# A change to a kernel

A Trainium2 kernel in raw Bass. Each change is traced through the code before it is run; then its result is given, and at the end why.

## The inputs

From the reference program:

~~~python
D_MODEL = 1024
BATCH = 1
SEQ = 256
DEPTH = 1
HEAD_DIM = 128
N_HEADS_MOBA = 8
N_HEADS_GDN = 8
MOBA_WIDTH = N_HEADS_MOBA * HEAD_DIM
GDN_WIDTH = N_HEADS_GDN * HEAD_DIM
MOBA_BLOCK = 256
MOBA_TOPK = 3
MOBA_Q_CHUNK = 32
GDN_CHUNK = 64
CONV_WIDTH = 4
ROPE_THETA = 10000.0
D_FF = -(-8 * D_MODEL // (3 * 256)) * 256
PLE_DIM = 256
EPS = 1e-6
IN_SIZES = (MOBA_WIDTH, MOBA_WIDTH, MOBA_WIDTH, 3 * GDN_WIDTH, GDN_WIDTH,
            N_HEADS_GDN, N_HEADS_GDN, D_MODEL, D_MODEL)
IN_SPLITS = tuple(int(s) for s in np.cumsum(IN_SIZES)[:-1])
IN_WIDTH = int(sum(IN_SIZES))
DEPTH_2 = 2
GRID_W = 64
CTX_LEN = 256
N_MOD = 6
SSD_HEADS = 16
SSD_HEAD_DIM = 64
SSD_INNER = SSD_HEADS * SSD_HEAD_DIM
SSD_GROUPS = 4
SSD_STATE = 128
SSD_CONV = 5
SSD_CHUNK = 128
SSD_BC = SSD_GROUPS * SSD_STATE
SSD_CONV_DIM = SSD_INNER + 2 * SSD_BC
SSD_STATE_COLS = SSD_CONV_DIM + 2 * SSD_HEADS
CF_CH = 1024
CF_KERNEL = 31
AB_IN = SSD_INNER + SSD_STATE_COLS + 2 * CF_CH
HG_HEADS = 8
def setup_inputs(seed=0):
    out = dict(first_inputs(seed))
    for name, value in second_inputs(seed + 1).items():
        if name != "x":
            out[name + "_2"] = value
    return out
def setup_inputs(seed=0):
    import zlib
    import numpy as np
    out = dict(_drawn_inputs(seed))
    spreads = {}
    factors = {'ctx_2': 4.794,
     'c_ctx_2': 3.672,
     'ssd_conv_b_2': 8.0,
     'ssd_d_2': 7.697,
     'ssd_norm_g_2': 3.192,
     'cf_dw_b_2': 8.0,
     'cf_ln_g_2': 4.587,
     'cf_ln_b_2': 27.106,
     'hg_lb_2': 21.544,
     'hg_norm_g_2': 3.378}
    for name, (base, spread) in spreads.items():
        noise = np.random.default_rng([zlib.crc32(name.encode()), seed]).standard_normal(out[name].shape)
        drawn = base * np.exp(spread * noise) if base else spread * noise
        out[name] = jnp.asarray(drawn.astype(out[name].dtype))
    for name, factor in factors.items():
        out[name] = (out[name] * factor).astype(out[name].dtype)
    return out
~~~

## The kernel

This version passes the check below. Parts that the changes do not touch are left out, as marked.

~~~python
from contextlib import ExitStack, contextmanager
import numpy as np
import concourse.bass as bass
from concourse import mybir
F32 = mybir.dt.float32
I32 = mybir.dt.int32
ALU = mybir.AluOpType
ACT = mybir.ActivationFunctionType
AX = mybir.AxisListType
P = 128
D = 1024
DC = D // P
# ... lines 13 to 18 left out
SLOTS = 6
WIDE = 256
SLOT = 2048
S_HEADS, S_HD, S_GROUPS = 16, 64, 4
EXPERTS = 16
CHOICES = 2
CAP = 64
# ... lines 26 to 32 left out
def constant_table():
# ... lines 34 to 71 left out
    c["before"] = np.tile((k[None, :] < k[:, None]).astype(f).reshape(1, 16), (P, 1))
# ... lines 73 to 93 left out
def vector_plan():
    pieces, cols, tile, row = [], {}, 0, 0
    for name, n in VECTORS:
        cols[name] = []
        done = 0
# ... lines 99 to 132 left out
            def _(pool):
                self.clear(pool)
# ... lines 135 to 137 left out
def stage(nc, *names):
    held = ExitStack()
    sems = [held.enter_context(nc.semaphore(f"{n}_{PAST.stages % 2}")) for n in names]
    with nc.Block() as block:
        @block.gpsimd
        def _(pool):
            PAST.clear(pool)
        yield (block, *sems)
    PAST.replace(held, sems)
class Feed:
    def __init__(self, nc, hold):
        self.buf = hold(nc.sbuf_tensor("weights", [P, SLOTS, SLOT], F32))
        self.loaded = [hold(nc.semaphore(f"weights_loaded{s}")) for s in range(SLOTS)]
        self.plans = []
# ... lines 152 to 157 stand in the diff
    def load(self, sp, src, shift=0):
        slot = self.issued % SLOTS
        k, n = src.shape[1], src.shape[2]
        dst = self.buf[:, slot, 0:k * n].rearrange("p (k n) -> p k n", k=k)
        sp.dma_start(dst, src).then_inc(self.loaded[slot], 16)
        self.issued += 1
# ... lines 164 to 167 left out
        k, n = shape
        return self.buf[:, slot, 0:k * n].rearrange("p (k n) -> p k n", k=k)
    def first(self, sp, units):
# ... lines 171 to 178 stand in the diff
                if before:
                    before(sp, 0, j)
                sp.wait_ge(matmuls_done, done[j - SLOTS])
                self.load(sp, source(0, j))
        else:
            with sp.Fori(0, iterations - 1) as i:
                for j in range(per):
                    if before:
                        before(sp, i + 1, j)
                    back = j + per - SLOTS
                    if back < per:
                        sp.wait_ge(matmuls_done, i * per_iteration + done[back])
                    else:
                        sp.wait_ge(matmuls_done, (i + 1) * per_iteration + done[back - per])
                    self.load(sp, source(i + 1, j))
# ... lines 194 to 205 stand in the diff
                self.load(sp, source(0, j))
class Kit:
    def __init__(self, nc, hold):
# ... lines 209 to 212 left out
        self.bank = [hold(nc.psum_tensor(f"bank{b}", [P, 512], F32)) for b in range(8)]
        self.feed = Feed(nc, hold)
# ... lines 215 to 229 left out
    def c(self, name, rows=P):
        at, n = CONST_AT[name]
        if name in FIRST_BLOCK_ONLY:
            return self.const_first[0:rows, at - KEPT_WORDS:at - KEPT_WORDS + n]
        return self.const[0:rows, at:at + n]
    def col(self, name, k=0):
        at = COLS[name][k]
        return self.vec[:, at:at + 1]
    def cols(self, name, k, n):
        at = COLS[name][k]
        assert COLS[name][k + n - 1] == at + n - 1
        return self.vec[:, at:at + n]
def turn(kit, groups):
    nc = kit.nc
    with stage(nc, "turned", "copied_v", "copied_a") as (block, turned, copied_v, copied_a):
# ... lines 245 to 256 left out
        def _(dve):
            for n, (sources, dst) in list(enumerate(groups))[0::2]:
                dve.wait_ge(turned, n + 1)
                total = sum(s.shape[0] for s in sources)
                src = kit.bank[n % 4][0:dst.shape[0], 0:total]
                if len(dst.shape) == 3:
                    src = src.rearrange("p (a b) -> p a b", a=dst.shape[1])
                dve.tensor_copy(dst, src).then_inc(copied_v, 1)
        @block.scalar
        def _(act):
            for n, (sources, dst) in list(enumerate(groups))[1::2]:
                act.wait_ge(turned, n + 1)
                total = sum(s.shape[0] for s in sources)
                src = kit.bank[n % 4][0:dst.shape[0], 0:total]
                if len(dst.shape) == 3:
                    src = src.rearrange("p (a b) -> p a b", a=dst.shape[1])
                act.copy(dst, src).then_inc(copied_a, 1)
# ... lines 274 to 312 left out
def rmsnorm(kit, x, parts, tiles=DC, width=D, loads=None, prepare=None, root_bank=1, tail=False, whole=None, by_vector_last=(3, 7)):
    nc = kit.nc
    T = x.shape[2]
# ... lines 316 to 329 left out
                def _(sp):
                    loads(sp)
# ... lines 332 to 399 left out
def project_programs(kit, x, ktiles, T, widths, evacuate):
    feed = kit.feed
    done, n = [], 0
# ... lines 403 to 427 left out
def project_steps(kit, x, ktiles, T, widths, banks):
    feed = kit.feed
    done, n = [], 0
# ... lines 431 to 433 left out
    bank = lambda n: kit.bank[banks[n % len(banks)]][:, 0:T]
# ... lines 435 to 449 left out
def project(kit, x, ktiles, T, widths, evacuate, engine="vector", before=None):
# ... lines 451 to 453 left out
        def _(sp):
            if before:
                before(sp)
            sync(sp, ready)
        @block.tensor
        def _(pe):
            tensor(pe, ready, evacuated)
        if engine == "vector":
            @block.vector
            def _(dve):
                drain(dve, ready, evacuated, step)
        else:
            @block.scalar
            def _(act):
                drain(act, ready, evacuated, step)
def project_loop(kit, x, T, iterations, evacuate, beside, norm):
    nc = kit.nc
    feed = kit.feed
    per = 2 * SLOTS
    with stage(nc, "tiles_ready", "evacuated", *norm.SIGNALS) as (block, ready, evacuated, *norm_signals):
        norm.bind(*norm_signals)
        @block.sync
        def _(sp):
            feed.run(sp, ready, [2 * (j + 1) for j in range(SLOTS)], per)
        @block.tensor
        def _(pe):
            with pe.Fori(0, iterations) as i:
                n = 0
                for j in range(SLOTS):
                    unit = feed.arrive(pe, (DC, WIDE), rounds=i)
                    for m in range(2):
                        pe.wait_ge(evacuated, i * per + n + 1)
# ... lines 486 to 494 left out
        def _(dve):
            dve.sem_inc(evacuated, 4)
            norm.vector(dve)
            with dve.Fori(0, iterations) as i:
                for n in range(per):
                    dve.wait_ge(ready, i * per + n + 1)
                    evacuate(dve, i, n, kit.bank[n % 4][:, 0:T]).then_inc(evacuated, 1)
        @block.scalar
        def _(act):
            beside(act)
def project_down(kit, x, T, unit_ktiles, evacuate, engine="vector", before=None):
    nc = kit.nc
    feed = kit.feed
    units = len(unit_ktiles)
    with stage(nc, "units_used", "evacuated", "step") as (block, used, evacuated, step):
        @block.sync
        def _(sp):
            if before:
                before(sp)
            feed.run(sp, used, [u + 1 for u in range(units - 1)] + [units - 1 + DC])
        @block.tensor
        def _(pe):
            at, total = 0, sum(unit_ktiles)
            for u, kt in enumerate(unit_ktiles):
                unit = feed.arrive(pe, (kt, D))
                for m in range(DC):
# ... lines 521 to 523 left out
                    if u == units - 1:
                        last.then_inc(used, 1)
                if u < units - 1:
                    last.then_inc(used, 1)
                at += kt
        def drain(eng):
            s = Signal(step)
            for m in range(DC):
                eng.wait_ge(used, units + m)
# ... lines 533 to 535 left out
            def _(dve):
                drain(dve)
        else:
            @block.scalar
            def _(act):
                drain(act)
# ... lines 542 to 549 left out
            def _(act):
                act.activation(r[:, 0, 0:1], kit.c("ones")[:, 0:1], ACT.Sqrt)
                for n in range(pairs):
                    act.activation(sq[:, n, :], x(n), ACT.Square).then_inc(squared, 1)
                for n in range(pairs):
                    act.wait_ge(mean_ready, n + 1)
                    act.activation(r[:, n, :], r[:, n, :], ACT.Sqrt).then_inc(root_ready, 1)
# ... lines 557 to 591 left out
def softplus(kit, x, out, n):
    nc = kit.nc
    with ExitStack() as mem:
# ... lines 595 to 597 left out
        with stage(nc, "a", "exp_ready", "one_plus", "log_ready", "v") as (block, a, exp_ready, one_plus, log_ready, vsem):
            @block.scalar
            def _(act):
                act.activation(e[:, :], x, ACT.Abs).then_inc(a, 1)
                act.wait_ge(a, 1)
                act.activation(e[:, :], e[:, :], ACT.Exp, scale=-1.0).then_inc(exp_ready, 1)
                act.wait_ge(one_plus, 1)
                act.activation(w[:, :], u[:, :], ACT.Ln).then_inc(log_ready, 1)
            @block.vector
            def _(dve):
                v = Signal(vsem)
                dve.wait_ge(exp_ready, 1)
# ... lines 610 to 616 left out
def rope(kit, qk):
    nc = kit.nc
    with ExitStack() as mem:
# ... lines 620 to 623 left out
        with stage(nc, "swapped", "bank_read", "v") as (block, swapped, bank_read, vsem):
            @block.tensor
            def _(pe):
                for n in range(8):
                    if n >= 2:
                        pe.wait_ge(bank_read, n - 1)
                    pe.matmul(kit.bank[n % 2][:, :], kit.c("rot"), qk[:, 2 * n:2 * n + 2, :].rearrange("p a b -> p (a b)"),
                              start=True, stop=True).then_inc(swapped, 1)
# ... lines 632 to 645 left out
def moba(kit, qkv, v_tok, y):
    nc = kit.nc
    scale = HD ** -0.5
    with ExitStack() as mem:
# ... lines 650 to 652 left out
        with stage(nc, "scored", "maxed", "exped", "normed", "pt_ready", "pt_copied", "y_ready", "y_copied", "v") as (
# ... lines 654 to 723 left out
            def _(act):
# ... lines 725 to 731 left out
                def copy_output(h):
                    act.wait_ge(y_ready, h + 1)
                    act.copy(y[:, h, :], kit.bank[4 + h % 2][:, 0:SEQ]).then_inc(y_copied, 1)
# ... lines 735 to 741 left out
def conv_and_norm_beside_project(kit, x, weight, heads, pre, projection, keep):
    nc = kit.nc
    sync, tensor, bank, tiles = projection
# ... lines 745 to 747 left out
    with ExitStack() as mem:
# ... lines 749 to 751 left out
        with stage(nc, "tiles_ready", "evacuated", "conv_ready", "finished", "squared", "summed", "mean_ready", "root_ready",
# ... lines 753 to 755 left out
            def _(sp):
                sync(sp, ready)
            @block.tensor
            def _(pe):
                def total(p):
# ... lines 761 to 763 left out
                    pe.matmul(kit.bank[4 + p % 2][:, :], kit.c("ones"), sq[:, p % 2, :], start=True, stop=True).then_inc(summed, 1)
# ... lines 765 to 822 left out
def attention_beside_project(kit, qkv, vt, y, projection, finish):
    nc = kit.nc
    scale = HD ** -0.5
    sync, tensor, bank, tiles = projection
    SWAPS, GROUPS = 8, 4
    swap_of = lambda n: (n % 2) * 4 + n // 2
    with ExitStack() as mem:
# ... lines 830 to 836 left out
        with stage(nc, "tiles_ready", "evacuated", "swapped", "swap_read", "rotated", "v_turned", "v_copied", "scored", "maxed", "exped",
# ... lines 838 to 844 left out
            def _(sp):
                sync(sp, ready)
# ... lines 847 to 950 left out
            def _(act):
# ... lines 952 to 956 left out
                def copy_output(h):
                    act.wait_ge(y_ready, h + 1)
                    act.copy(y[:, h, :], kit.bank[4 + h % 2][:, 0:SEQ]).then_inc(y_copied, 1)
                for n in range(tiles):
                    act.wait_ge(ready, n + 1)
                    finish(act, n, bank(n)).then_inc(evacuated, 1)
                    if n >= 4 and n % 2 == 0 and n // 2 - 2 < HEADS:
# ... lines 964 to 970 stand in the diff
    for k in range(DC):
        for g in range(4):
            last = pe.matmul(bank[32 * g:32 * g + 32, at:at + P], kit.cond[:, k, :],
                             units[g // 2][:, k, (g % 2) * P:(g % 2 + 1) * P], start=k == 0, stop=k == DC - 1)
            if k == DC - 1 and g in (1, 3):
                last.then_inc(used, 1)
def gdn_scalars(kit, u, w_ba, bias, alog, mem):
# ... lines 978 to 981 left out
    sums = kit.bank[1][:, 0:16].rearrange("p (t n) -> p t n", t=2)
    totals = kit.bank[1][:, 16:24]
    cond, staged, chunks = kit.cond, kit.staged, MOD_CHUNKS[0]
    e, one, ln = [mem.enter_context(kit.sb(n, [P, 2, HEADS])) for n in ("sp_e", "sp_u", "sp_w")]
    with stage(nc, "cond_zeroed", "cond_ready", "used", "drained", "ba_ready", "beta_ready", "raw_ready", "abs_ready", "e_ready", "one_plus", "log_ready",
               "g_ready", "sums_ready", "copied", "exp_ready", "v") as (
            block, cond_zeroed, cond_ready, used, drained, ba_ready, beta_ready, raw_ready, abs_ready, e_ready, one_plus, log_ready, g_ready, sums_ready,
            copied, exp_ready, vsem):
        @block.sync
        def _(sp):
            kit.feed.run(sp, used, [j + 1 for j in range(2 * len(chunks))])
        @block.tensor
        def _(pe):
            kit.wait_small(pe)
            for t in range(2):
                for k in range(DC):
                    last = pe.matmul(b0[:, t, :], u[:, k, t * P:(t + 1) * P], w_ba[:, k, :], start=k == 0, stop=k == DC - 1)
# ... lines 999 to 1010 stand in the diff
            act.activation(cond[:, :, 0], kit.cols("c_ctx_2", 0, 8), ACT.Silu).then_inc(cond_ready, 1)
            act.activation(cond[:, :, 1], kit.cols("c_2", 0, 8), ACT.Silu).then_inc(cond_ready, 1)
            act.wait_ge(ba_ready, 1)
# ... lines 1014 to 1016 left out
            act.wait_ge(abs_ready, 1)
            act.activation(e[:, :, :], e[:, :, :], ACT.Exp, scale=-1.0).then_inc(e_ready, 1)
# ... lines 1019 to 1031 stand in the diff
            dve.memset(cond[:, :, :], 0.0).then_inc(cond_zeroed, 1)
            kit.wait_small(dve)
            dve.wait_ge(beta_ready, 1)
# ... lines 1035 to 1043 left out
            dve.scalar_tensor_tensor(g[:, :, :], raw[:, :, :], -1.0, alog[:, :].unsqueeze(1).broadcast_to([P, 2, 8]),
                                     ALU.mult, ALU.mult).then_inc(g_ready, 1)
            dve.wait_ge(sums_ready, 1)
            v.link(dve, dve.tensor_copy(gc[:, :, :], sums))
            dve.tensor_tensor(kdec[:, 0, :], totals, gc[:, 0, :], ALU.subtract).then_inc(copied, 1)
# ... lines 1049 to 1055 stand in the diff
    kT = lambda h, t: qkv[:, 8 + h0 + h, t * P:(t + 1) * P]
    q4 = lambda t: qkv[:, h0:h0 + 4, t * P:(t + 1) * P]
    k4 = lambda t: qkv[:, 8 + h0:12 + h0, t * P:(t + 1) * P]
    v1 = lambda h, t: qkv[:, 16 + h0 + h, t * P:(t + 1) * P]
    four = lambda ap: ap.rearrange("p (h n) -> p h n", h=4)
    with ExitStack() as mem:
        new = lambda name, n: mem.enter_context(kit.sb(name, [P, n, 4, P]))
        ktok, vtok = new("k_tok", 2), new("v_tok4", 2)
        at, attn = new("a_t", 2), new("attn_t", 2)
        flat = lambda ap: ap.rearrange("p h n -> p (h n)")
        turn(kit, [([kT(h, t) for h in range(4)], flat(ktok[:, t])) for t in range(2)]
             + [([v1(h, t) for h in range(4)], flat(vtok[:, t])) for t in range(2)])
        with ExitStack() as mem2:
# ... lines 1069 to 1076 stand in the diff
                        for h in range(4):
                            pe.matmul(kit.bank[t][:, h * P:(h + 1) * P], g[:, t, h0 + h:h0 + h + 1].broadcast_to([P, P]),
                                      kit.c("tri_f"), start=True, stop=True)
                        for h in range(4):
                            last = pe.matmul(kit.bank[2 + t][:, h * P:(h + 1) * P],
                                             beta[:, t, h0 + h:h0 + h + 1].broadcast_to([P, P]), kit.c("ident"),
                                             start=True, stop=True)
                        last.then_inc(rows_ready, 1)
# ... lines 1085 to 1087 left out
                    for t in range(2):
                        pe.wait_ge(kb_ready, t + 1)
                        for h in range(4):
# ... lines 1091 to 1096 stand in the diff
                    for t in range(2):
                        dve.wait_ge(rows_ready, t + 1)
                        for h in range(4):
                            ins = dve.scalar_tensor_tensor(dec[:, t, h, :], kit.bank[t][:, h * P:(h + 1) * P],
                                                           gc[:, t, h0 + h:h0 + h + 1], kit.c("neg_f"), ALU.subtract, ALU.add)
                            ins.then_inc(args_ready, 1)
                        dve.tensor_tensor(kb[:, t], k4(t), four(kit.bank[2 + t][:, :]), ALU.mult).then_inc(kb_ready, 1)
                        col = (lambda s: s[:, t, h0:h0 + 4].unsqueeze(2).broadcast_to([P, 4, P]))
                        v.by(dve.tensor_tensor(vtok[:, t], vtok[:, t], col(beta), ALU.mult))
                        v.by(dve.tensor_tensor(ktok[:, t], ktok[:, t], col(kdec if t == 0 else kbe), ALU.mult))
                    dve.wait_ge(exp_ready, 2)
                    v.by(dve.tensor_tensor(qe[:, 0], q4(1), eg[:, 0], ALU.mult))
                    dve.wait_ge(exp_ready, 3)
                    for t in range(2):
                        dve.wait_ge(products_ready, t + 1)
# ... lines 1112 to 1114 left out
                def _(act):
                    act.wait_ge(args_ready, 4)
                    act.activation(dec[:, 0], dec[:, 0], ACT.Exp).then_inc(exp_ready, 1)
# ... lines 1118 to 1123 stand in the diff
                block, masked, p_ready, p_copied, ed_ready, e_done, d_done, mod_used, mod_drained):
            bank_of = lambda b: kit.bank[6 + (b // 4 - chunks[0] // 4)]
            @block.sync
            def _(sp):
                kit.feed.run(sp, mod_used, [j + 1 for j in range(2 * len(chunks))])
            @block.tensor
            def _(pe):
                def below(level, t):
# ... lines 1132 to 1134 left out
                        pe.wait_ge(p_copied, n - 1)
                        pe.wait_ge(d_done, n - 1)
                    for h in range(4):
# ... lines 1138 to 1148 stand in the diff
                    if level in (3, 5) and later:
                        b = later.pop(0)
                        modulation_chunk(kit, pe, mod_used, b, bank_of(b))
# ... lines 1152 to 1174 left out
            def _(act):
                for level in range(7):
                    for t in range(2):
# ... lines 1178 to 1181 left out
                        act.copy(pm[:, t], four(kit.bank[t][:, :])).then_inc(p_copied, 1)
                act.wait_ge(mod_used, 2 * len(chunks))
                for q in sorted({b // 4 for b in chunks}):
                    at = [(b % 4) * P for b in chunks if b // 4 == q]
                    act.copy(kit.staged[:, q, at[0]:at[-1] + P], bank_of(4 * q)[:, at[0]:at[-1] + P]).then_inc(mod_drained, 1)
# ... lines 1187 to 1203 left out
        with stage(nc, "u_ready", "w_ready", "s_ready", "n_ready", "o_ready", "a_copied", "v_copied") as (
# ... lines 1205 to 1231 left out
            def _(act):
                act.wait_ge(u_ready, 1)
                act.copy(vn0, four(kit.bank[0][:, :])).then_inc(a_copied, 1)
                act.wait_ge(n_ready, 1)
                act.copy(vn1, four(kit.bank[3][:, :])).then_inc(a_copied, 1)
                act.wait_ge(o_ready, 1)
                act.copy(out[:, h0:h0 + 2, :], kit.bank[4][:, :].rearrange("p (a b) -> p a b", a=2)).then_inc(a_copied, 1)
            @block.vector
            def _(dve):
                dve.wait_ge(w_ready, 1)
                dve.tensor_scalar(nw, four(kit.bank[1][:, :]), -1.0, None, ALU.mult).then_inc(v_copied, 1)
                dve.wait_ge(s_ready, 1)
                dve.tensor_copy(s1, four(kit.bank[2][:, :])).then_inc(v_copied, 1)
                dve.wait_ge(o_ready, 1)
                dve.tensor_copy(out[:, h0 + 2:h0 + 4, :], kit.bank[5][:, :].rearrange("p (a b) -> p a b", a=2)).then_inc(v_copied, 1)
def gated_hidden(kit, x, T, widths, hidden, zero, norm):
    nc = kit.nc
    feed = kit.feed
    done, m = [], 0
# ... lines 1251 to 1259 left out
            def _(pool):
                pool.memset(zero, 0.0).then_inc(zeroed, 1)
                pool.wait_ge(zeroed, 1)
                for r in range(MOST_ROWS // P):
                    pool.dma_start(kit.token_rows[r * P:(r + 1) * P, :], zero).then_inc(kit.rows_zeroed, 16)
                pool.wait_ge(kit.rows_zeroed, 16 * (MOST_ROWS // P))
            @block.sync
            def _(sp):
                feed.run(sp, pair_ready, done)
# ... lines 1269 to 1286 left out
            def _(act):
                for n in range(done[-1]):
                    act.wait_ge(pair_ready, n + 1)
                    if n >= 2:
                        act.wait_ge(hidden_ready, n - 1)
                    act.activation(sg[:, n % 2, :], kit.bank[n % 2][:, 0:T], ACT.Silu).then_inc(silu_ready, 1)
            @block.vector
            def _(dve):
                norm.vector(dve)
                for n in range(done[-1]):
                    dve.wait_ge(silu_ready, n + 1)
                    dve.tensor_tensor(hidden[:, n, :], sg[:, n % 2, :], kit.bank[2 + n % 2][:, 0:T], ALU.mult).then_inc(hidden_ready, 1)
# ... lines 1299 to 1311 left out
        def _(sp):
            sp.dma_start(kit.const[:, 0:FIRST_CONST], const[:, 0:FIRST_CONST]).then_inc(const_loaded, 16)
            sp.dma_start(x[:, :, :], inp["x"][0].rearrange("(t p) d -> p t d", p=P)).then_inc(x_loaded, 16)
            kit.feed.first(sp, range(2))
            sp.wait_ge(const_loaded, 16)
            sp.wait_ge(x_loaded, 16)
        @block.vector
        def _(dve):
            dve.memset(rows[:, :, :], 0.0).then_inc(rows_zeroed, 1)
        @block.scalar
        def _(act):
            act.wait_ge(rows_zeroed, 1)
            act.dma_start(rows[row:row + count, tile, :], rows_of(name, inp[name])[first:first + count]).then_inc(gain_loaded, 16)
            act.wait_ge(gain_loaded, 16)
# ... lines 1326 to 1353 left out
            def _(act):
                act.dma_start(raw[:, :, :], src.rearrange("(t p) d -> p t d", p=P)).then_inc(loaded, 16)
                act.wait_ge(loaded, 16)
        turn(kit, [([raw[:, t, (c + j) * P:(c + j + 1) * P] for j in range(2) for t in range(2)], out(c))
                   for c in range(0, tiles, 2)])
def vector_only(kit, program):
    with stage(kit.nc, "v") as (block, vsem):
        @block.vector
        def _(dve):
            program(dve, Signal(vsem))
def first_block(kit, inp, h, mem0, zg, rest, rest_turned):
    nc = kit.nc
    pair = lambda ap: ap.rearrange("p a b -> p (a b)")
    with ExitStack() as mem:
# ... lines 1368 to 1372 left out
        ob = new("o_b", DC)
        with ExitStack() as m2:
            qkv = m2.enter_context(kit.sb("qkv_b", [P, 24, SEQ]))
            project_loop(kit, ux, SEQ, 2, lambda e, i, n, ps: e.tensor_scalar(
                qkv[:, bass.ds(i * 12 + n, 1), :].rearrange("p a b -> p (a b)"), ps, 1.0, None, ALU.mult), rest[1], norm)
            rest_turned()
            with ExitStack() as m3:
                qkv_a = m3.enter_context(kit.sb("qkv_a", [P, 24, SEQ]))
                conv_and_norm_beside_project(kit, qkv, lambda tap, c: kit.col("conv_w", tap * 24 + c),
                                             lambda p: pair(qkv[:, 2 * p:2 * p + 2, :]), [HD ** -0.5] * 4 + [1.0] * 4,
                                             project_steps(kit, ux, DC, SEQ, [WIDE] * 13, (0, 1, 2, 3)),
                                             lambda act, n, ps: act.copy(qkv_a[:, n, :], ps) if n < 24 else act.activation(zg[:, n - 24, :], ps, ACT.Silu))
                vt = m3.enter_context(kit.sb("v_tokens", [P, 2, D]))
                attention_beside_project(kit, qkv_a, vt, ya, project_steps(kit, ux, DC, SEQ, [WIDE] * 11, (6, 7)),
                                         lambda act, n, ps: act.activation(zg[:, n + 2, :], ps, ACT.Silu if n < 6 else ACT.Sigmoid))
# ... lines 1388 to 1394 stand in the diff
            merged = m2.enter_context(kit.sb("merged", [P, DC, SEQ]))
            tmp = m2.enter_context(kit.sb("gated_b", [P, 2, SEQ]))
            project(kit, lambda k: ya[:, k, :], DC, SEQ, [WIDE] * 4,
# ... lines 1398 to 1401 left out
            project(kit, lambda k: ob[:, k, :], DC, SEQ, [WIDE] * 4, add_b)
# ... lines 1403 to 1405 left out
        with ExitStack() as m2:
            hidden = m2.enter_context(kit.sb("ffn_hidden", [P, FF_TILES, SEQ]))
            gated_hidden(kit, ux, SEQ, [WIDE] * 11, hidden, ob[:, 0:4, :].rearrange("p c t -> p (c t)"), norm)
            project_down(kit, lambda k: hidden[:, k, :], SEQ, [2] * 11, lambda e, s, m, ps: e.tensor_copy(ya[:, m, :], ps))
        rmsnorm(kit, ya, [(slice(0, SEQ), lambda c: h[:, c, :], lambda c: kit.col("ln_post_ffn", c), None, lambda c: h[:, c, :])])
        with ExitStack() as m2:
            pt = m2.enter_context(kit.sb("p_turned", [P, 2, SEQ]))
            load_turned(kit, inp["p"][0, 0], lambda c: pair(pt[:, c:c + 2, :]), 2, "p")
            project(kit, lambda k: pt[:, k, :], 2, SEQ, [1024], lambda e, s, n, ps: e.tensor_copy(ob[:, n, :], ps))
            rmsnorm(kit, ob, [(slice(0, SEQ), lambda c: ya[:, c, :], lambda c: kit.col("ln_ple", c), None, None)])
# ... lines 1416 to 1431 left out
    for chunks in MOD_CHUNKS:
# ... lines 1433 to 1442 left out
AB_Z, AB_XBC, AB_DT, AB_V, AB_G, AB_END = 0, 1024, 3072, 3104, 4128, 5152
# ... lines 1444 to 1452 left out
    rows, at = (4 * P, 4 * P * (j // 2)) if j < 4 else (2 * P, 2 * P * (j - 4))
# ... lines 1454 to 1456 left out
def plan_second(feed, inp):
# ... lines 1458 to 1460 left out
    units = even_units(ab, kpn(inp["mod_w_2"][1]))
# ... lines 1462 to 1471 left out
def modulation_columns(kit, staged, mod, layer):
    base = kit.cols("mod_b_2", layer * 48, 48).rearrange("p (q b g) -> p q b g", q=3, g=4)
    with stage(kit.nc, "turned", "v") as (block, turned, vsem):
        @block.tensor
        def _(pe):
            for q in range(3):
                for b in range(4):
                    last = pe.transpose(kit.bank[q][:, b * P:(b + 1) * P], staged[:, q, b * P:(b + 1) * P], kit.c("ident"))
                last.then_inc(turned, 1)
        @block.vector
        def _(dve):
            for q in range(3):
                dve.wait_ge(turned, q + 1)
                for who in range(2):
                    dve.tensor_tensor(mod[:, 16 * q:16 * q + 16, who].rearrange("p (b g) -> p b g", g=4),
                                      kit.bank[q][:, :].rearrange("p (b g n) -> p b g n", b=4, g=4)[:, :, :, who], base[:, q], ALU.add).then_inc(vsem, 1)
# ... lines 1488 to 1502 left out
def even_units(ab, mod_w):
    units = [ab[:, :, base + WIDE * j:base + WIDE * (j + 1)] for j in range(4) for base in (AB_G, AB_V)]
    for i in range(EVEN_PAIRS):
        at = AB_XBC + WIDE * i if i < 8 else AB_Z + WIDE * (i - 8)
        units += [ab[:, :, at:at + WIDE]] + [mod_w[:, :, WIDE * j:WIDE * (j + 1)] for j in (2 * i, 2 * i + 1)]
    return units
def even_projections(kit, hn, line, xbc, z, acc, cond, mod, norm):
    nc = kit.nc
    feed = kit.feed
# ... lines 1512 to 1529 left out
    with ExitStack() as mem:
        sg = mem.enter_context(kit.sb("gate_sigmoid", [P, 3, T2]))
        conv31 = mem.enter_context(kit.sb("conv31_sum", [P, DC, (GRID_W + PAD) * ROWS + LAT_AT]))
        staged = mem.enter_context(kit.sb("mod_staged", [P, 512]))
# ... lines 1534 to 1537 left out
        with stage(nc, "made", "freed_a", "freed_v", "conv31_ready", "conv_ready", "finished", "staged_copied", "turned", "summed", "mean_ready",
# ... lines 1539 to 1544 left out
            def _(pool):
                pool.memset(line[:, :, :], 0.0).then_inc(line_zeroed, 1)
            @block.sync
            def _(sp):
                feed.run(sp, made_sem, released)
            @block.tensor
            def _(pe):
# ... lines 1552 to 1568 left out
                def modulate(b):
                    units = [feed.arrive(pe, (DC, WIDE)) for _ in range(2)]
# ... lines 1571 to 1609 left out
            def _(dve):
# ... lines 1611 to 1642 left out
                base = kit.cols("mod_b_2", 48, 48).rearrange("p (q b g) -> p q b g", q=3, g=4)
# ... lines 1644 to 1689 left out
            def _(act):
# ... lines 1691 to 1700 left out
                for i in range(EVEN_PAIRS):
                    for m in (2 * i, 2 * i + 1):
                        act.wait_ge(made_sem, made.after(("side", m)))
                        if m < 16:
                            act.copy(xbc[:, m, :], side_tile(m)[:, :]).then_inc(freed_a, 1)
                        else:
                            act.activation(z[:, m - 16, :], side_tile(m)[:, :], ACT.Silu).then_inc(freed_a, 1)
                    if i % 4 == 3:
# ... lines 1709 to 1711 left out
                        act.copy(staged[:, :], kit.bank[4 + i // 4][:, :]).then_inc(staged_copied, 1)
# ... lines 1713 to 1728 left out
def ssd(kit, inp, hn, xbc, z, out, spare):
    nc = kit.nc
    NT = T2 // P
    with ExitStack() as mem:
        y = hn.rearrange("p c t -> p (c t)").rearrange("p (t d) -> p t d", t=NT)
        with ExitStack() as m2:
# ... lines 1735 to 1741 left out
            with ExitStack() as m3:
# ... lines 1743 to 1759 left out
                    def _(act):
                        kit.wait_small(act)
                        act.activation(alog[:, :], alog[:, :], ACT.Exp).then_inc(a_ready, 1)
                    @block.vector
                    def _(dve):
                        dve.wait_ge(quartered, 1)
                        dve.tensor_copy(quarters[:, :], kit.bank[1][:, :]).then_inc(quarters_copied, 1)
                        dve.wait_ge(dt_ready, 1)
                        dve.tensor_tensor(dt[:, :, :], pdt, bias[:, :].unsqueeze(1).broadcast_to([P, NT, 32]), ALU.add).then_inc(vsem, 1)
                softplus(kit, flat(dt[:, :, :]), flat(dt[:, :, :]), NT * 32)
                with stage(nc, "la_ready", "sums_ready", "copied", "finished", "v") as (block, la_ready, sums_ready, copied, finished, vsem):
# ... lines 1771 to 1773 left out
                    def _(dve):
# ... lines 1775 to 1777 left out
                        dve.wait_ge(sums_ready, 1)
# ... lines 1779 to 1784 left out
                    def _(pe):
                        pe.wait_ge(la_ready, 1)
                        pe.matmul(flat(pt), kit.c("ones"), flat(la[:, :, :]), start=True, stop=True)
                        for t in range(NT):
                            pe.matmul(ps[:, t, 0:16], kit.c("tri_f"), la[:, t, 0:16], start=True, stop=True)
                            last = pe.matmul(ps[:, t, 16:32], kit.c("tri_r"), la[:, t, 16:32], start=True, stop=True)
                        last.then_inc(sums_ready, 1)
                    @block.scalar
                    def _(act):
                        act.wait_ge(copied, 1)
                        act.activation(eac[:, :, :], acum[:, :, :], ACT.Exp).then_inc(finished, 1)
                        act.activation(toend[:, :, :], toend[:, :, :], ACT.Exp).then_inc(finished, 1)
                        act.activation(etot[:, :, :], etot[:, :, :], ACT.Exp).then_inc(finished, 1)
            by_head = lambda ap: ap.rearrange("p (h q) -> p h q", q=S_HD)
            spread = lambda ap, n: ap.unsqueeze(2).broadcast_to([P, n, S_HD])
            with ExitStack() as m3:
# ... lines 1801 to 1803 left out
                with stage(nc, "cb_ready", "cb_copied", "rows_ready", "args_ready", "exp_ready", "m_ready", "xdt_ready",
# ... lines 1805 to 1808 left out
                    def _(pe):
                        def prepare(q):
# ... lines 1811 to 1815 left out
                            for d in range(2):
                                if q >= 2:
                                    pe.wait_ge(args_ready, 2 * (q - 2) + d + 1)
# ... lines 1819 to 1823 left out
                                last.then_inc(rows_ready, 1)
# ... lines 1825 to 1840 left out
                    def _(dve):
                        def args(q):
                            t, g = steps[q]
                            for d in range(2):
                                dve.wait_ge(rows_ready, 2 * q + d + 1)
# ... lines 1846 to 1851 left out
                                ins.then_inc(args_ready, 1)
                        args(0)
                        for q, (t, g) in enumerate(steps):
# ... lines 1855 to 1861 left out
                            for d in range(2):
                                dve.wait_ge(exp_ready, 2 * q + d + 1)
# ... lines 1864 to 1868 left out
                    def _(act):
                        def exps(q):
# ... lines 1871 to 1873 left out
                            act.copy(cb[:, q % 2, :], kit.bank[q % 2][:, 0:P]).then_inc(cb_copied, 1)
# ... lines 1875 to 1952 left out
def even_output(kit, y, xbc, z, so, cf, residual, loads):
    nc = kit.nc
    feed = kit.feed
    FOURTH = T2 // 4
    tiles, HALF = 2 * DC, DC // 2
    with ExitStack() as mem:
        sq = mem.enter_context(kit.sb("squares", [P, DC, T2]))
        rstd = mem.enter_context(kit.sb("rstd", [P, FOURTH]))
        with stage(nc, "turned", "skipped", "gated", "squared", "summed", "mean_ready", "root_ready", "inverted", "spread", "scaled", "ready", "evacuated", "v") as (
# ... lines 1962 to 1965 left out
            def _(sp):
                sp.wait_ge(gated, DC)
                loads(sp)
                feed.run(sp, ready, [2 * j + 2 for j in range(tiles // 2)])
            @block.tensor
            def _(pe):
# ... lines 1972 to 1986 left out
                def sums():
# ... lines 1988 to 2012 left out
            def _(act):
                act.activation(rstd[:, 0:1], kit.c("ones")[:, 0:1], ACT.Sqrt)
                for c in range(DC):
                    act.wait_ge(gated, c + 1)
                    act.activation(sq[:, c, :], so[:, c, :], ACT.Square).then_inc(squared, 1)
                act.wait_ge(mean_ready, 1)
                act.activation(rstd[:, :], rstd[:, :], ACT.Sqrt).then_inc(root_ready, 1)
# ... lines 2020 to 2050 left out
def route(kit, inp, hn, T, share, tokens, places_of, over_rows, norm):
    nc = kit.nc
    NT = T // P
    with ExitStack() as mem:
# ... lines 2055 to 2073 left out
            v.by(dve.tensor_tensor(ge[:, 0:G], ge[:, 0:G], table("before"), ALU.mult))
# ... lines 2075 to 2103 left out
            def _(act):
                norm.scalar(act)
                act.wait_ge(scored, 1)
                act.activation(score[:, :, :], ps, ACT.Sigmoid).then_inc(sigmoid_ready, 1)
                for n, (t, c) in enumerate(groups):
                    act.wait_ge(turned, n + 1)
                    act.copy(tokens[:, t, c * P:(c + 4) * P], kit.bank[2 + n % 4][:, :]).then_inc(copied, 1)
# ... lines 2111 to 2132 left out
        with stage(nc, "counted", "v") as (block, counted, vsem):
            before = kit.bank[0][:, 0:NT * 16].rearrange("p (t n) -> p t n", t=NT)
# ... lines 2135 to 2137 left out
            def _(pe):
                for t in range(NT):
                    last = pe.matmul(total, kit.c("ones"), chosen[:, t, :], start=t == 0, stop=t == NT - 1)
                for t in range(NT):
                    for s in range(t + 1):
                        last = pe.matmul(before[:, t, :], kit.c("ones") if s < t else kit.c("tri_f"), chosen[:, s, :], start=s == 0, stop=s == t)
                last.then_inc(counted, 1)
# ... lines 2145 to 2158 left out
                v.by(dve.tensor_tensor_scan(upto[:, :], kit.c("ones")[:, 0:16], start[:, :], 0.0, ALU.mult, ALU.add))
# ... lines 2160 to 2181 left out
def experts(kit, T, table, share, tokens, add, inp, layer, places_of, ahead, spare):
    nc = kit.nc
    feed = kit.feed
# ... lines 2185 to 2188 left out
    weights, places, start, upto, _, _, _ = share
    most = EXPERTS + max(1, (CHOICES * T - 1) // CAP)
# ... lines 2191 to 2236 left out
            def _(pool):
                pool.wait_ge(kit.rows_zeroed, 16 * (MOST_ROWS // P))
                for which_row in range(2):
                    for t in range(NT):
                        pool.indirect_dma_start(rows[:, :], bass.IndirectOffsetOnAxis(ap=places_of[:, which_row, t:t + 1], axis=0),
                                                tokens[:, t, :], None).then_inc(rows_written, 16)
# ... lines 2243 to 2439 left out
    feed = kit.feed
# ... lines 2441 to 2746 left out
def hgrn2(kit, x2, hn, out, norm):
    nc = kit.nc
    feed = kit.feed
    C = 64
    NCH = SEQ // C
# ... lines 2752 to 2754 left out
    with ExitStack() as mem:
# ... lines 2756 to 2772 left out
        chunks = lambda ap: ap.rearrange("p (c t) -> p c t", c=NCH)
        with stage(nc, "tile_ready", "evacuated", "shifted", "lower_exp", "f_ready", "log_ready", "rel_ready", "exp_ready",
# ... lines 2775 to 2788 left out
            def _(sp):
                feed.run(sp, tile_ready, [4, 8, 12, 16])
                feed.run(sp, tile_ready, [VBLOCKS + 6 * j + n for j in range(4) for n in (4, 5, 6)]
                         + [VBLOCKS + 24 + 2 * j for j in range(1, 5)])
            @block.vector
            def _(dve):
# ... lines 2795 to 2815 left out
                def sums(n):
# ... lines 2817 to 2963 left out
            def _(pe):
# ... lines 2965 to 2977 left out
                units = {}
# ... lines 2979 to 3130 left out
            def _(sp):
                sp.dma_start(out_dram[0].rearrange("(t p) d -> p t d", p=P), rows[:, :, :]).then_inc(stored, 16)
                sp.wait_ge(stored, 16)
def build(nc, inp, const, out):
    with ExitStack() as mem:
        kit = Kit(nc, mem.enter_context)
# ... lines 3137 to 3149 left out
        kit.small = {name: tensor for name, (tensor, _) in small.items()}
        x2 = mem.enter_context(kit.sb("x_both", [P, DC, 2 * SEQ]))
        h = x2[:, :, SEQ:2 * SEQ]
        kit.cond = mem.enter_context(kit.sb("cond", [P, DC, 32]))
        kit.mod = mem.enter_context(kit.sb("mod", [P, 48, 2]))
# ... lines 3155 to 3188 left out
~~~

## The check

Each version is built for the chip and then run in the instruction-level simulator with its race detector on. The run must end, and the outputs must be finite and agree with the reference within bounds. A version can fail by a data race, a semaphore race, a deadlock, NaN or inf, wrong values, a read of memory that it has not written, or a refusal by the build. The simulator fills memory that was never written with NaN and refuses most reads of bytes that still belong to an earlier tile.

## Change 1, to the kernel above

~~~diff
--- before.py
+++ after.py
@@ -152,6 +152,7 @@
         self.at = 0
         self.issued = 0
         self.taken = 0
+        self.left = SLOTS
     def plan(self, iterations, per, source):
         assert iterations == 1 or per % SLOTS == 0
         self.plans.append((iterations, per, source))
@@ -171,8 +172,10 @@
         _, per, source = self.plans[0]
         for j in units:
             self.load(sp, source(0, j))
-    def run(self, sp, matmuls_done, done, per_iteration=0, before=None):
+    def run(self, sp, matmuls_done, done, per_iteration=0, before=None, most_ahead=SLOTS):
         iterations, per, source = self.plans[self.at]
+        for j in range(self.left, min(SLOTS, per)):
+            self.load(sp, source(0, j))
         base = self.issued - min(SLOTS, per)
         if iterations == 1:
             for j in range(SLOTS, per):
@@ -194,12 +197,14 @@
             self.issued += per * (iterations - 2)
         def used_up(back):
             sp.wait_ge(matmuls_done, (back // per) * per_iteration + done[back % per])
-        self.run_ahead(sp, self.issued - base, used_up)
-    def run_ahead(self, sp, units, used_up):
+        self.run_ahead(sp, self.issued - base, used_up, most_ahead)
+    def run_ahead(self, sp, units, used_up, most=SLOTS):
         self.at += 1
+        self.left = SLOTS
         if self.at < len(self.plans):
             _, per, source = self.plans[self.at]
-            for j in range(min(SLOTS, per)):
+            self.left = min(SLOTS, per, most)
+            for j in range(self.left):
                 if units + j >= SLOTS:
                     assert units + j - SLOTS < units
                     used_up(units + j - SLOTS)
@@ -964,7 +969,7 @@
                         exps(n // 2 - 2)
                     if n >= 7 and n % 2 == 1 and (n - 7) // 2 < HEADS:
                         copy_output((n - 7) // 2)
-MOD_CHUNKS = ((0, 1, 2, 3, 4), (5, 6, 7, 8), (9, 10, 11))
+MOD_CHUNKS = ((0, 1), (2, 3), (4, 5, 6), (7, 8), (9, 10, 11))
 def modulation_chunk(kit, pe, used, b, bank):
     units = [kit.feed.arrive(pe, (DC, WIDE)) for _ in range(2)]
     at = (b % 4) * P
@@ -999,12 +1004,11 @@
             last.then_inc(ba_ready, 1)
             pe.wait_ge(cond_ready, 2)
             for b in chunks:
-                if b == chunks[-1]:
-                    pe.wait_ge(g_ready, 1)
-                    pe.matmul(totals, kit.c("ones"), g[:, 0, :], start=True, stop=True)
-                    pe.matmul(sums[:, 0, :], kit.c("tri_f"), g[:, 0, :], start=True, stop=True)
-                    pe.matmul(sums[:, 1, :], kit.c("tri_f"), g[:, 1, :], start=True, stop=True).then_inc(sums_ready, 1)
-                modulation_chunk(kit, pe, used, b, kit.bank[4 + b // 4])
+                modulation_chunk(kit, pe, used, b, kit.bank[4])
+            pe.wait_ge(g_ready, 1)
+            pe.matmul(totals, kit.c("ones"), g[:, 0, :], start=True, stop=True)
+            pe.matmul(sums[:, 0, :], kit.c("tri_f"), g[:, 0, :], start=True, stop=True)
+            pe.matmul(sums[:, 1, :], kit.c("tri_f"), g[:, 1, :], start=True, stop=True).then_inc(sums_ready, 1)
         @block.scalar
         def _(act):
             act.wait_ge(cond_zeroed, 1)
@@ -1019,13 +1023,11 @@
             act.activation(alog[:, :], alog[:, :], ACT.Exp).then_inc(e_ready, 1)
             act.wait_ge(one_plus, 1)
             act.activation(ln[:, :, :], one[:, :, :], ACT.Ln).then_inc(log_ready, 1)
+            act.wait_ge(used, 2 * len(chunks))
+            act.copy(staged[:, 0, 0:2 * P], kit.bank[4][:, 0:2 * P]).then_inc(drained, 1)
             act.wait_ge(copied, 1)
             act.activation(egc[:, :, :], gc[:, :, :], ACT.Exp).then_inc(exp_ready, 1)
             act.activation(kdec[:, 0, :], kdec[:, 0, :], ACT.Exp).then_inc(exp_ready, 1)
-            act.wait_ge(used, 8)
-            act.copy(staged[:, 0, :], kit.bank[4][:, :]).then_inc(drained, 1)
-            act.wait_ge(used, 10)
-            act.copy(staged[:, 1, 0:P], kit.bank[5][:, 0:P]).then_inc(drained, 1)
         @block.vector
         def _(dve):
             v = Signal(vsem)
@@ -1049,7 +1051,7 @@
             dve.wait_ge(exp_ready, 1)
             v.by(dve.tensor_tensor(kbe[:, :, :], beta[:, :, :], egc[:, :, :], ALU.mult))
     return beta, g, gc, kbe, kdec
-def gdn_group(kit, h0, qkv, scal, out, chunks):
+def gdn_group(kit, h0, qkv, scal, out, first_chunks, chunks):
     nc = kit.nc
     beta, g, gc, kbe, kdec = scal
     qT = lambda h, t: qkv[:, h0 + h, t * P:(t + 1) * P]
@@ -1069,8 +1071,12 @@
             new2 = lambda name, n: mem2.enter_context(kit.sb(name, [P, n, 4, P]))
             qe = new("q_decayed", 1)
             dec, kb, eg = new2("decay_t", 2), new2("k_beta_t", 2), new2("exp_rows", 1)
-            with stage(nc, "rows_ready", "args_ready", "exp_ready", "kb_ready", "products_ready", "v", "qe_sem") as (
-                    block, rows_ready, args_ready, exp_ready, kb_ready, products_ready, vsem, qe_sem):
+            with stage(nc, "rows_ready", "args_ready", "exp_ready", "kb_ready", "products_ready", "v", "mod_used", "mod_drained") as (
+                    block, rows_ready, args_ready, exp_ready, kb_ready, products_ready, vsem, mod_used, mod_drained):
+                first_bank_of = lambda b: kit.bank[2 + b - first_chunks[0]]
+                @block.sync
+                def _(sp):
+                    kit.feed.run(sp, mod_used, [j + 1 for j in range(2 * len(first_chunks))], most_ahead=SLOTS - 2 * len(first_chunks))
                 @block.tensor
                 def _(pe):
                     for t in range(2):
@@ -1091,6 +1097,8 @@
                             last = pe.matmul(kit.bank[6 + t][:, h * P:(h + 1) * P], kT(h, t), kb[:, t, h, :],
                                              start=True, stop=True)
                         last.then_inc(products_ready, 1)
+                    for b in first_chunks:
+                        modulation_chunk(kit, pe, mod_used, b, first_bank_of(b))
                 @block.vector
                 def _(dve):
                     v = Signal(vsem)
@@ -1118,6 +1126,10 @@
                     act.wait_ge(args_ready, 8)
                     act.activation(eg[:, 0], four(kit.bank[1][:, :]), ACT.Exp).then_inc(exp_ready, 1)
                     act.activation(dec[:, 1], dec[:, 1], ACT.Exp).then_inc(exp_ready, 1)
+                    for b in first_chunks:
+                        act.wait_ge(mod_used, 2 * (b - first_chunks[0]) + 2)
+                        at = b % 4 * P
+                        act.copy(kit.staged[:, b // 4, at:at + P], first_bank_of(b)[:, at:at + P]).then_inc(mod_drained, 1)
         e, d, pm, am = new("inverse_t", 2), new("inverse", 2), new("below", 2), new("a_joined", 2)
         bcast = lambda name: kit.c(name).unsqueeze(1).broadcast_to([P, 4, P])
         with stage(nc, "masked", "p_ready", "p_copied", "ed_ready", "e_done", "d_done", "mod_used", "mod_drained") as (
@@ -1138,11 +1150,10 @@
                         rhs = d[:, t, h, :] if level else kit.c("ident")
                         last = pe.matmul(kit.bank[t][:, h * P:(h + 1) * P], am[:, t, h, :], rhs, start=True, stop=True)
                     last.then_inc(p_ready, 1)
-                for b in chunks[0:2]:
-                    modulation_chunk(kit, pe, mod_used, b, bank_of(b))
+                modulation_chunk(kit, pe, mod_used, chunks[0], bank_of(chunks[0]))
                 below(0, 0)
                 below(0, 1)
-                later = list(chunks[2:])
+                later = list(chunks[1:])
                 for level in range(1, 7):
                     for t in range(2):
                         below(level, t)
@@ -1388,7 +1399,7 @@
             kit.staged = m2.enter_context(kit.sb("mod_staged", [P, 3, 512]))
             scal = gdn_scalars(kit, u, kit.small["w_ba"], kit.small["dt_bias"], kit.small["a_log"], m2)
             for h0 in (0, 4):
-                gdn_group(kit, h0, qkv, scal, ob, MOD_CHUNKS[1 + h0 // 4])
+                gdn_group(kit, h0, qkv, scal, ob, *MOD_CHUNKS[1 + h0 // 2:3 + h0 // 2])
             modulation_columns(kit, kit.staged, kit.mod, 0)
         gated_head_norm(kit, lambda n: pair(ob[:, 2 * n:2 * n + 2, :]), lambda n: pair(zg[:, 2 * n:2 * n + 2, :]), 4, kit.col("gdn_norm"))
         with ExitStack() as m2:
~~~

### Trace

1. Hunks in order.
- `Feed.__init__` gains `self.left = SLOTS`.
- `run` gains `most_ahead` and loads units `range(self.left, min(SLOTS, per))` first. `run_ahead` caps its prefetch at `most` and stores the count in `left`.
- `MOD_CHUNKS` becomes five tuples of 2, 2, 3, 2 and 3 chunks.
- `gdn_scalars`, PE: all chunks go to bank 4, and the `totals`/`sums` matmuls on bank 1 move after them.
- `gdn_scalars`, Act: one copy of `bank[4][:, 0:2P]` after `used` 4 moves ahead of the `copied` wait.
- `gdn_group` takes `first_chunks`. Its first stage drops `qe_sem`, gains `mod_used`/`mod_drained`, a sync program, modulation in banks 2 and 3, and Act copies into `kit.staged`.
- The second stage runs `chunks[0]` first and the rest at levels 3 and 5.
- The caller passes `*MOD_CHUNKS[1 + h0 // 2:3 + h0 // 2]`.

2. Do plans and consumers line up? `for chunks in MOD_CHUNKS:` builds the plans; its body is left out. At two units a chunk, the runs pass `done` lists of 4, 4, 6, 4, 6. `gdn_scalars` takes `MOD_CHUNKS[0]`. For h0=0 the slice is [1:3], giving (2,3) and (4,5,6). For h0=4 it is [3:5], giving (7,8) and (9,10,11). Consumption follows the tuple order.

3. Feed arithmetic, with plan 0's first unit numbered a and unit u in slot u mod 6. In `gdn_scalars`, a..a+3 are already loaded, since the plan before it ran with the default cap: `left` = 4 and `range(4, 4)` is empty. `base = issued - 4`, so `units` = 4. The next plan has per 4: j=0 and 1 give 4 and 5, below 6, so a+4 and a+5 load at once into slots last held by a-2 and a-1, units of an earlier stage. For j=2 and 3, `used_up(0)` and `used_up(1)` wait for `used` 1 and 2, and a+6, a+7 replace a, a+1. `left` is 4.

4. First stage, h0=0: `range(4, 4)` is empty and `units` = 4. `most_ahead = 6 - 4 = 2`, so `left = min(6, 6, 2) = 2`. Units a+8 and a+9 load without a wait into the slots of a+2 and a+3, consumed in `gdn_scalars`. SP waits on `mod_used` nowhere here.

5. Second stage, h0=0: `range(2, 6)` loads a+10..a+13 with no wait, into the slots of a+4..a+7. Could PE still be reading those? Their readers are the first stage's modulation matmuls. Act waits there for `mod_used` 2 and 4, the last increment of each chunk, before its copies, and then the `nc.Block()` ends. In `modulation_chunk` the increments sit at `k == DC - 1` on g 1 and 3, after every matmul of that unit; the Trainium skill states for TensorE that matmuls start and complete in program order. The overwrite therefore follows the last read through Act and the stage end. The kernel already carries prefetched slots over stage ends.

6. `base` is computed after those loads: `issued - 6` is a+8, and `units` = 6. Next plan per 4: j=0..3 wait for `mod_used` 1..4, then load a+14..a+17 over a+8..a+11. At h0=4 the first stage adds a+18 and a+19 over a+12 and a+13, consumed in an earlier stage; the second stage loads a+20..a+23 over a+14..a+17. After the last, a default-cap `run_ahead` restores `left = min(SLOTS, per)`, so later runs add no loads. For the first plan `left` is SLOTS, so nothing is loaded twice.

7. Can a `loaded[slot]` wait be met by the wrong increment? Each slot is reloaded only after PE consumed it, hence after its arrival wait had passed. The body of `arrive` is partly left out, but load order and take order both remain sequential.

8. Does the new order in `gdn_scalars` make a cycle? PE: ba, `cond_ready` 2, four units, then `g_ready`. Act: beta, Abs, Exp and Ln up to `log_ready`, then `used` 4, then `copied`. DVE's `g_ready` needs the Ln, which Act issues ahead of the `used` wait. PE's chunks need only `cond_ready`, set by Act's first activations, and DMA arrivals. `sums_ready`, then `copied`, then `exp_ready` follow in line. SP's waits of 1 and 2 are met by chunk 0. There is no cycle.

9. Banks there: Act reads bank 4 only after `used` 4, when PE can be writing only bank 1. The copied columns 0:256 are what chunks 0 and 1 write at `at` 0 and 128, and four quadrants fill 128 rows. Is `drained`, now 1 rather than 2, awaited anywhere? No printed line does so; some DVE lines are left out.

10. First stage, bank reuse. Banks 2 and 3 hold the beta rows. Their reader is `dve.tensor_tensor(kb[:, t], k4(t), four(kit.bank[2 + t]...)).then_inc(kb_ready, 1)`. PE executes `pe.wait_ge(kb_ready, t + 1)` for t=0 and 1 before `for b in first_chunks`, so both reads have completed when modulation writes begin. The closing DVE operations after `products_ready` are left out; the printed kk products are in banks 6 and 7. Act's last exponential reads bank 1.

11. Act against PE on these banks: for (2,3), Act waits 2, then reads bank 2 columns 256:384 while PE may be in bank 3; then waits 4 and reads bank 3 columns 384:512. For (7,8): `at` is 384 in bank 2 and 0 in bank 3, copied to `staged[:, 1, 384:512]` and `staged[:, 2, 0:128]`. A chunk per bank keeps the engines off the same bank. Each group's `start` clears only its own bank and quadrant bits, and nothing else is accumulating there.

12. Does the first stage stall? Act's waits come after its exponentials, so DVE gets `exp_ready` 3. PE issues `products_ready` before modulation, so DVE is not held. Modulation needs a+4..a+7, already issued in the previous stage.

13. Second stage: `later` has two entries; the `if level in (3, 5)` stands outside the `t` loop, so each is popped once. `mod_used` reaches 6 = `2 * len(chunks)`. For (4,5,6), q=1 and bank 6 columns 0:384; for (9,10,11), q=2 and columns 128:512. The Act copy slices agree. Bank 6 was already used at this stage's start, and bank 7 falls idle.

14. Coverage of `staged`: row 0 from chunks 0,1 and 2,3; row 1 from 4,5,6 and 7; row 2 from 8 and 9,10,11. All twelve 128-column parts are written before `modulation_columns` reads them.

15. Is `qe_sem` used elsewhere? The `qe` write uses `v.by`; no printed line names `qe_sem`. Three short runs of that stage's lines are left out, so a residual name risk remains. `mod_used` in consecutive stages gets different parity names, so one is cleared while the other is live.

16. No printed line fails. The riskiest new access is the waitless reload of four slots at the second stage's start, closed by Act's `mod_used` waits and the stage end; next is modulation into banks 2 and 3, closed by `pe.wait_ge(kb_ready, t + 1)`. The forecast is a pass.

Verdict before the run: it passes the check (chance of passing: 90 in 100).

### Result

The version passed the check. It also gave the right result on a Trainium2 chip.

## Why change 1 passed

A near version failed with a data race:

~~~text
PsumBankConflict: PSUM bank conflict (core 0): Activation READ(bank2) and the earlier PE WRITE(bank2) both use PSUM bank 2, partitions 0-31, and nothing orders them: the earlier instruction is PE instruction #923 and engine Activation is only synchronized with PE instructions through #910.
Prior Instruction I-2351 :  PE Matmult out=[dt.float32@bank2_set+384:[[512, 32], [1, 128]]] in=[dt.float32@weights_set+768:[[12288, 128], [1, 128]], dt.float32@cond_10_set+96:[[256, 128], [1, 32]]] start_tensor_calc=False stop_tensor_calc=False tile_size=(128, 32) tile_position=(0, 0) 
[cut]
~~~

From that version to this one:

~~~diff
--- before.py
+++ after.py
@@ -1074,5 +1074,5 @@
             with stage(nc, "rows_ready", "args_ready", "exp_ready", "kb_ready", "products_ready", "v", "mod_used", "mod_drained") as (
                     block, rows_ready, args_ready, exp_ready, kb_ready, products_ready, vsem, mod_used, mod_drained):
-                first_bank_of = lambda b: kit.bank[2 + (b // 4 - first_chunks[0] // 4)]
+                first_bank_of = lambda b: kit.bank[2 + b - first_chunks[0]]
                 @block.sync
                 def _(sp):
~~~

The easiest place to break is the first stage of `gdn_group`. PE runs two modulation chunks in a row, while Act copies each one out as soon as `act.wait_ge(mod_used, 2 * (b - first_chunks[0]) + 2)` lets it.

That wait covers only the chunk being copied; it does not hold back the next one. The line that keeps this right is `first_bank_of = lambda b: kit.bank[2 + b - first_chunks[0]]`, with chunk 2 in bank 2 and chunk 3 in bank 3. The earlier beta rows in those banks are covered by `pe.wait_ge(kb_ready, t + 1)`.

The near version used `b // 4 - first_chunks[0] // 4`, which is 0 for both 2 and 3, so both chunks shared bank 2. Its message shows Act reading bank 2 against a PE write at `bank2_set+384`, the columns of chunk 3. The operand offsets 768 and 96 give k = 3 and partitions 0-31 give g = 0, the thirteenth matmul of that chunk. Act was synchronized through #910, and 910 + 13 = 923, so #910 is likely chunk 2's last matmul. For (7, 8) the old formula already gave banks 2 and 3.

The deciding rule is in the message and on the PSUM page: TensorE writes and ScalarE reads of one bank and quadrant must be ordered, disjoint columns included. The near version on a chip: not run.

The trace in hindsight. The forecast was right. Step 11 decided it: Act reads bank 2 "while PE may be in bank 3", which is exactly what the near version lacked; step 10 closed the older reads of both banks. The slot numbers in steps 3 to 6 recount correctly.

Step 15 is false in a count: "Three short runs of that stage's lines are left out"; the printed listing leaves out two runs in that stage, one in PE's program and one after `dve.wait_ge(products_ready, t + 1)`. Step 10 is false in a detail that decides nothing: Act's last exponential works on `dec[:, 1]` in SBUF, and the one before it, into `eg[:, 0]`, is the one that reads bank 1. In step 12 the "previous stage" is the one in `gdn_scalars`; the stage of `turn` lies between it and the first stage of `gdn_group`.

Steps 2, 7, 9, 10 and 15 rested partly on left-out lines: the plan body, `arrive`, possible waits on `drained`, the closing DVE operations and `qe_sem`. The pass settles these doubts for the checker, and the right chip result agrees.

To carry over. When a copy-out by one engine is moved to overlap later TensorE matmuls, compute the bank of every chunk from the real indices: a wait for one chunk does not order the next chunk's writes, so unless TensorE waits for the copy-out before it writes the next chunk, or the copying engine waits for the next chunk too before it copies (as Act does with `used` 4 in `gdn_scalars`), the two need different banks (or quadrants), not merely different columns.
